# A change to a kernel

A Trainium2 kernel in Tile. Each change is traced through the code before it is run; then its result is given, and at the end why.

## The inputs

From the reference program:

~~~python
D_MODEL = 1024
BATCH = 1
SEQ = 1024
DEPTH = 1
DEC_BATCH = 1
DEC_SEQ = 32
PAST_LEN = 512
CHUNK = 64
Q_BLOCK = 128
PLE_DIM = 256
EPS = 1e-6
A_HEADS = D_MODEL // 128
A_DIM = 64
A_VDIM = 2 * A_DIM
R_HEADS = D_MODEL // 128
R_DK = 64
R_DV = 128
ROPE_BASE = 10000.0
D_FF = -(-8 * D_MODEL // (3 * 256)) * 256
IN_WIDTHS = (
    A_HEADS * 2 * A_DIM,
    A_HEADS * 2 * A_DIM,
    A_HEADS * A_VDIM,
    R_HEADS * R_DK,
    R_HEADS * R_DK,
    R_HEADS * R_DV,
    R_HEADS * R_DV,
    D_MODEL,
    D_MODEL,
)
IN_WIDTH = sum(IN_WIDTHS)
kernel_name = "diffattn_retention_gated_stream_step"
_drawn_inputs = setup_inputs
def setup_inputs(seed: int = 0) -> dict:
    key = jax.random.key(seed)
    ks = jax.random.split(key, 24)
    f32 = jnp.float32
    def nrm(k, shape, s):
        return jax.random.normal(k, shape, f32) * s
    def gain(k, shape):
        return 1.0 + 0.02 * jax.random.normal(k, shape, f32)
    return {
        "x_prompt": nrm(ks[0], (BATCH, SEQ, D_MODEL), 1.0),
        "x_sample": nrm(ks[1], (DEC_BATCH, DEC_SEQ, D_MODEL), 1.0),
        "cache_attn_k": nrm(ks[2], (DEPTH, DEC_BATCH, PAST_LEN, A_HEADS, 2 * A_DIM), 1.0),
        "cache_attn_v": nrm(ks[3], (DEPTH, DEC_BATCH, PAST_LEN, A_HEADS, A_VDIM), 1.0),
        "state_ret": nrm(ks[4], (DEPTH, DEC_BATCH, R_HEADS, R_DK, R_DV), 0.5),
        "p_prompt": nrm(ks[5], (DEPTH, BATCH, SEQ, PLE_DIM), 1.0),
        "p_sample": nrm(ks[6], (DEPTH, DEC_BATCH, DEC_SEQ, PLE_DIM), 1.0),
        "w_in": nrm(ks[7], (DEPTH, D_MODEL, IN_WIDTH), D_MODEL ** -0.5),
        "g_mix_norm": gain(ks[8], (DEPTH, D_MODEL)),
        "g_q_norm": gain(ks[9], (DEPTH, A_DIM)),
        "g_k_norm": gain(ks[10], (DEPTH, A_DIM)),
        "lam_q": nrm(ks[11], (DEPTH, 2, A_DIM), 0.1),
        "lam_k": nrm(ks[12], (DEPTH, 2, A_DIM), 0.1),
        "g_sub_norm": gain(ks[13], (DEPTH, A_VDIM)),
        "g_ret_norm": gain(ks[14], (DEPTH, R_HEADS, R_DV)),
        "w_o": nrm(ks[15], (DEPTH, D_MODEL, D_MODEL), D_MODEL ** -0.5),
        "g_ffn_norm": gain(ks[16], (DEPTH, D_MODEL)),
        "w_ff_gate": nrm(ks[17], (DEPTH, D_MODEL, D_FF), D_MODEL ** -0.5),
        "w_ff_up": nrm(ks[18], (DEPTH, D_MODEL, D_FF), D_MODEL ** -0.5),
        "w_ff_down": nrm(ks[19], (DEPTH, D_FF, D_MODEL), D_FF ** -0.5),
        "g_ple_norm": gain(ks[20], (DEPTH, D_MODEL)),
        "w_ple": nrm(ks[21], (DEPTH, PLE_DIM, D_MODEL), PLE_DIM ** -0.5),
        "w_ple_gate": nrm(ks[22], (DEPTH, D_MODEL, D_MODEL), D_MODEL ** -0.5),
    }
def setup_inputs(seed=0):
    import zlib
    import numpy as np
    out = dict(_drawn_inputs(seed))
    spreads = {}
    factors = {'g_q_norm': 6.523,
     'lam_k': 8.0,
     'g_sub_norm': 6.88,
     'g_ret_norm': 8.0,
     'g_ffn_norm': 4.478,
     'g_ple_norm': 8.0}
    for name, (base, spread) in spreads.items():
        noise = np.random.default_rng([zlib.crc32(name.encode()), seed]).standard_normal(out[name].shape)
        drawn = base * np.exp(spread * noise) if base else spread * noise
        out[name] = __import__('jax').numpy.asarray(drawn.astype(out[name].dtype))
    for name, factor in factors.items():
        out[name] = (out[name] * factor).astype(out[name].dtype)
    return out
~~~

## The kernel

This version passes the check below. Parts that the changes do not touch are left out, as marked.

~~~python
import math
from contextlib import ExitStack
import numpy as np
import concourse.bass as bass
import concourse.bass_isa as bass_isa
import concourse.tile as tile
from concourse import mybir
from concourse._compat import with_exitstack
F32 = mybir.dt.float32
F16 = mybir.dt.float16
BF16 = mybir.dt.bfloat16
I32 = mybir.dt.int32
AF = mybir.ActivationFunctionType
ALU = mybir.AluOpType
AX = mybir.AxisListType
PSUM = bass.MemoryType.PSUM
ABSMAX = bass_isa.ReduceOp.absmax
P = 128
D = 1024
KD = D // P
T = 1056
TP = 1024
TS = 32
NT = 9
H = 8
FF = 2816
NF = FF // P
PAST = 512
CH = 352
NCH = 3
NW = 4
WIDTH = (352, 352, 176, 176)
START = (0, 352, 704, 880)
NS = 13
EPS = 1e-6
LAM_INIT = 0.8 - 0.6 * math.exp(-0.3 * 0)
NEG = -3.0e38
LAG = 4
NQ = 6
FAR = 4
MARGIN = 0.3
def _f(x):
    return float(x)
LAT = 0.13
def V(n, f=1.0, x=0.0):
    return {"V": 0.07 + x + f * n / 960.0}
def S(n, x=0.0):
    return {"S": 0.1 + x + n / 1200.0}
def G(n, x=0.0):
    return {"G": 0.15 + x + 0.0021 * n}
def M(us):
    return {"M": us}
def DM(mb):
    return {"D": mb * 2.9}
def either(*ds):
    out = {}
    for d in ds:
        out.update(d)
    return out
class Flow:
    def __init__(self, buffers):
        self.free = {e: 0.0 for e in "MVSGD"}
        self.buffers = {k: [0.0] * n for k, n in buffers.items()}
        self.waiting = {k: [] for k in buffers}
        self.events, self.sleepers = {}, {}
        self.ready, self.n, self.now = [], 0, 0.0
    def add(self, gen, prio=0, at=None):
        self.n += 1
        self._step([gen, prio, self.n, self.now if at is None else at, None, False], None)
    def _step(self, c, value):
        while True:
# ... lines 72 to 112 left out
            elif kind == "prio":
                c[1] = key
            elif kind == "delay":
                c[3] += key
            elif kind == "wait":
# ... lines 118 to 121 left out
    def run(self):
        while self.ready:
            best = None
            for c in self.ready:
                for e, us in c[4].items():
                    start = max(c[3], self.free[e])
                    k = (start + 0.0 if len(c[4]) == 1 else start + 0.3 * us, c[1], c[2])
                    if best is None or k < best[0]:
                        best = (k, c, e, start, us)
            _, c, e, start, us = best
            self.ready.remove(c)
            self.free[e] = start + us
            c[3] = start + us + (0.0 if e == "M" else LAT)
            self._step(c, e)
        assert not self.sleepers and not any(self.waiting.values())
def iter_later(key, us):
    yield ("delay", us)
    yield ("put", key)
def drain(gen):
    spec = next(gen, None)
    while spec is not None:
        try:
            spec = gen.send(next(iter(spec)) if isinstance(spec, dict) else None)
        except StopIteration:
            return
@with_exitstack
def kernel_body(
# ... lines 149 to 164 left out
    cst: bass.AP,
    rows: bass.AP,
    dec: bass.AP,
    grn: bass.AP,
# ... lines 169 to 173 left out
):
    nc = tc.nc
    DT = tc.tile_pool
# ... lines 177 to 179 left out
    pw_d = dram.tile([KD, P, T], F32, name="pw_d")
    x1_d = dram.tile([KD, P, T], F32, name="x1_d")
    mix_d = dram.tile([H, P, 2, T], F16, name="mix_d")
    a_d = dram.tile([NF - NS, P, 2, T], F16, name="a_d")
    def sm(n, tag, bufs=2, dt=F32):
        return small.tile([P, n], dt, tag=tag, name=tag, bufs=bufs)
    def p2of(out, src, n, tag, norm=False):
        c = sm(n, tag + "c")
        yield V(n)
        nc.vector.tensor_scalar(out=c, in0=src, scalar1=1e-6 if tag == "gn" else 1e-36 if norm else 1e-18,
                                scalar2=1e36 if norm else 1e18, op0=ALU.max, op1=ALU.min)
        yield V(n)
        if norm:
            nc.vector.tensor_scalar(out=out.bitcast(I32), in0=c.bitcast(I32), scalar1=1, scalar2=0x7F800000,
                                    op0=ALU.logical_shift_right, op1=ALU.bitwise_and)
            return
        nc.vector.tensor_scalar(out=out.bitcast(I32), in0=c.bitcast(I32), scalar1=0x7F800000,
                                scalar2=None, op0=ALU.bitwise_and)
    cst_sb = const.tile([P, 3, P], F32, name="cst_sb")
# ... lines 199 to 202 left out
    neghalf = const.tile([P, 4], F32, name="neghalf")
    nc.vector.memset(neghalf, -0.5)
    gcol_sb = const.tile([P, 3, KD], F32, name="gcol_sb")
    gS = const.tile([P, 3, KD], F32, name="gS")
    gd = const.tile([P, 3], F32, name="gd")
    mixun = const.tile([P, H], F32, name="mixun")
# ... lines 209 to 211 left out
    def stage():
        return stg.tile([P, 2 * T], F32, tag="st", name="st")
    def wtile():
        return wpool.tile([P, 3 * NF * P], F16, tag="w", name="w")
    def spread_max(amax, n, tag, at_bank=None):
        if at_bank is None:
            yield ("wait", "id")
        key, pool = at_bank or ("o", ps_o)
        yield ("get", key)
        yield M(0.1)
        pt = pool.tile([P, 512], F32, tag=key, name="mt")
        nc.tensor.transpose(out=pt[0:n, 0:P], in_=amax, identity=id32)
        yield V(P)
        mc = sm(1, tag + "mc")
# ... lines 226 to 235 left out
    def weight_scale(amax, n, gi, tag, pool=True, norm=False, total=False, at_bank=None):
        p2 = sm(n, tag + "p2", 3)
        if total:
            if at_bank is None:
                yield ("wait", "id")
            key, psum = at_bank or ("o", ps_o)
            yield ("get", key)
            yield M(0.06)
            ps = psum.tile([P, 512], F32, tag=key, name="mt")[:, 0:1]
            nc.tensor.matmul(out=ps, lhsT=ones16, rhs=amax, start=True, stop=True)
            yield ("delay", 0.3 if at_bank else 0.0)
            yield from p2of(p2, ps, n, tag, norm)
            yield ("put", key)
# ... lines 249 to 270 left out
    def weight_scale_now(amax, n, gi, tag):
        g = weight_scale(amax, n, gi, tag)
        try:
            while True:
                next(g)
        except StopIteration as e:
            return e.value
    pending = []
    def step():
        if pending:
            pending.pop(0)()
    def norm_steps(acc, dg, tag, split, late=0, W=CH):
        pending.extend([lambda: None] * late)
        B = W // 4
        box = []
        def first():
            ps = pss.tile([P, 512], F32, tag="ss", name="ss")
# ... lines 288 to 299 left out
        def second():
            ps, d = box
            nc.tensor.matmul(out=ps[:, 0:W], lhsT=ones32[0:B], rhs=d[0:B], start=True, stop=True)
            split(ps[:, 0:W])
        pending.extend((first, second))
    def split_x(g, xhi, xlo, xf, k, rs, gi):
        nc.vector.scalar_tensor_tensor(out=g, in0=xf, scalar=gS[:, gi, k:k + 1], in1=rs, op0=ALU.mult, op1=ALU.mult)
        nc.scalar.copy(xhi, g)
        eng = nc.gpsimd if k % 2 else nc.vector
        eng.tensor_tensor(out=xlo, in0=g, in1=xhi, op=ALU.subtract)
    def square_sum(pool, xf, k0, k1, acc, W=CH):
        for k in range(k0, k1):
            sq = acc if k == 0 else pool.tile([P, W], F32, tag="sq", name="sq")
            nc.scalar.activation(sq, xf(k), AF.Square)
            if k:
                nc.vector.tensor_tensor(out=acc, in0=acc, in1=sq, op=ALU.add)
    ENG = {"V": nc.vector, "S": nc.scalar, "G": nc.gpsimd}
    def copy(e, out, in_):
        (nc.scalar.copy if e == "S" else ENG[e].tensor_copy)(out, in_)
    at = [0]
    def load_block_steps(src, w, b, gi, tag, rowf, out, tail=False, due=None, late=None, hold=None):
        yield ("get", "st")
        st = stage()[:, 0:KD * 256].rearrange("p (k c) -> p k c", k=KD)
# ... lines 323 to 329 left out
        else:
            yield DM(1.0)
            nc.sync.dma_start(out=st, in_=src)
            yield ("delay", 3.0)
        norm = rowf is None and not tail
        am4 = sm(4, "wam4", 3)
# ... lines 336 to 372 left out
    def split_block(w, b, st, s, sk, due=None):
# ... lines 374 to 395 left out
    def mm3(ps, wh, wl, ah, al, first, last):
        nc.tensor.matmul(out=ps, lhsT=wh, rhs=ah, start=first, stop=False)
        nc.tensor.matmul(out=ps, lhsT=wh, rhs=al, start=False, stop=False)
        nc.tensor.matmul(out=ps, lhsT=wl, rhs=ah, start=False, stop=last)
    def pair_tile():
        return wtile()[:, 0:KD * 1024].rearrange("p (k a c) -> p k a c", k=KD, a=2), [None, None]
    def load_pair(srcs, gi, tag, rowf=None):
        w, d = pair_tile()
        for b in range(2):
            drain(load_block_steps(srcs[b], w, b, gi, tag, rowf, d, True))
        return w, d
    with ExitStack() as pa:
        xh = xh_pool.tile([P, KD, 2, T], F16, tag="xh", name="xh")
        ca = pa.enter_context(DT(name="ca", bufs=1))
        xs = ca.tile([P, KD, 2 * TS], F16, name="xs")
        id16 = ca.tile([P, P], F16, name="id16")
        mrow = ca.tile([P, P], BF16, name="mrow")
        nc.vector.memset(mrow, 0.0)
        nc.vector.memset(mrow[0:1, 0:64], 1.0)
        mneg = ca.tile([P, 64], BF16, name="mneg")
        nc.vector.memset(mneg, 0.0)
        nc.vector.memset(mneg[0:1], NEG)
        dec_sb = ca.tile([P, H, 2], F32, name="dec_sb")
        gqk = ca.tile([P, 2, P], F32, name="gqk")
        qkp2 = ca.tile([P, 2], F32, name="qkp2")
        scs = ca.tile([P, 1], F32, name="scs")
        kun = ca.tile([P, 1], F32, name="kun")
        kbound = ca.tile([P, 1], F32, name="kbound")
        lam = ca.tile([P, 1], F32, name="lam")
        nlam = ca.tile([P, 1], F32, name="nlam")
        lsc = ca.tile([P, 1], F32, name="lsc")
        lun = ca.tile([P, 1], F32, name="lun")
        gsub = ca.tile([P, P], F32, name="gsub")
        mb_a = ca.tile([P, 1], F32, name="mb_a")
# ... lines 430 to 433 left out
        ps_s = pa.enter_context(DT(name="ps_s", bufs=1, space=PSUM))
        ps_o = pa.enter_context(DT(name="ps_o", bufs=3, space=PSUM))
        cs_sb = hp.tile([P, NT, 2, 32], F32, name="cs_sb")
        kT = hp.tile([P, 4, T], F16, name="kT")
        vh = hp.tile([P, NT, 2, P], F16, name="vh")
        oa = hp.tile([P, NQ, P], F32, name="oa")
        qk = hp.tile([P, NQ, P], F32, name="qk")
        qz = [hp.tile([P, P], F32, name="qz%d" % j) for j in range(2)]
        for j in range(2):
            nc.gpsimd.memset(qz[j][64:128], 0.0)
        S2 = hp.tile([P, 2, P], F32, name="S2")
        nc.gpsimd.memset(S2[64:128], 0.0)
        s02 = hp.tile([P, 2, P], F32, name="s02")
        suz = hp.tile([P, 4, P], F32, name="suz")
# ... lines 448 to 452 left out
        gsc = ca.tile([P, 3], F32, name="gsc")
        def const_a():
            yield DM(0.03)
            nc.sync.dma_start(out=gcol_sb, in_=gcol)
            yield ("delay", 2.0)
            yield V(24)
            ga_ = sm(3, "ga")
# ... lines 460 to 470 left out
        def const_c():
            yield DM(0.2)
            nc.sync.dma_start(out=cst_sb, in_=cst)
            yield ("delay", 2.0)
            yield ("set", "id")
            yield ("wait", ("x", 0))
            yield V(P)
            nc.vector.tensor_copy(id16, id32)
        def const_g():
            yield DM(0.03)
            nc.sync.dma_start(out=gb[0:1], in_=gbc[0:1])
            yield ("delay", 2.0)
            yield ("wait", "id")
            for j in range(2):
# ... lines 485 to 487 left out
                pt = ps_o.tile([P, 512], F32, tag="o", name="t")
                nc.tensor.matmul(out=pt, lhsT=ones32[0:1], rhs=gb[0:1, js], start=True, stop=True)
                yield S(512)
                nc.scalar.copy(gb[:, js], pt)
                yield ("put", "o")
            yield ("set", "gb")
        def const_b():
# ... lines 495 to 497 left out
            rows_sb = wk.tile([P, 3, P], F32, tag="th", name="th").rearrange("p a c -> p (a c)")
            lam_sb = wk.tile([P, 2, P], F32, tag="z", name="z", bufs=3)
            yield DM(0.33)
            nc.sync.dma_start(out=rows_sb, in_=rows)
            nc.sync.dma_start(out=lam_sb, in_=lamqk.rearrange("p a b c -> p a (b c)"))
            nc.sync.dma_start(out=dec_sb, in_=dec)
            yield ("delay", 2.0)
            yield V(24)
            nc.vector.tensor_scalar(out=gS[:, 1], in0=gS[:, 1], scalar1=0.25, scalar2=None, op0=ALU.mult)
# ... lines 507 to 565 left out
        def norm_x(i):
            R = P if i < NT - 1 else TS
# ... lines 568 to 579 left out
            nc.sync.dma_start(out=xf[0:R], in_=xN[i, 0:R])
            yield ("delay", 3.0)
            yield ("get", "p")
            yield S(D, 0.1)
            sq = pp_.tile([P, 1024], F32, tag="p", name="xsq")
# ... lines 585 to 599 left out
            for b in range(2):
                yield ("get", "o")
                yield M(0.45)
                pt = ps_o.tile([P, 512], F32, tag="o", name="t").rearrange("p (b c) -> p b c", b=4)[:, :, 0:R]
                for k in range(4):
                    nc.tensor.transpose(out=pt[:, k], in_=xf[0:R, (4 * b + k) * P:(4 * b + k + 1) * P], identity=id32[0:R, 0:R])
                if b:
                    yield ("put", "xc")
# ... lines 608 to 611 left out
                hi, lo = [xh[:, ks, a, i * P:i * P + P] if i < NT - 1 else xs[:, ks, a * TS:(a + 1) * TS] for a in range(2)]
                g = yield either(S(4 * R), V(4 * R))
                copy(g, hi, pt)
                yield V(4 * R)
                nc.vector.tensor_tensor(out=lo, in0=pt, in1=hi, op=ALU.subtract)
                yield ("put", "o")
            yield ("set", ("x", i))
        def project(w, ps, i, s):
            t0 = i * P
            if i < NT - 1:
                for k in range(KD):
# ... lines 623 to 625 left out
                    yield M(0.65)
                    xhi = xh[:, k, 0, t0:t0 + P]
                    nc.tensor.matmul(out=ps, lhsT=xhi, rhs=w[:, k, 0], start=(k == 0), stop=False)
                    nc.tensor.matmul(out=ps, lhsT=xhi, rhs=w[:, k, 1], start=False, stop=False)
                    nc.tensor.matmul(out=ps, lhsT=xh[:, k, 1, t0:t0 + P], rhs=w[:, k, 0], start=False, stop=(k == KD - 1))
                return
            for g in range(4):
# ... lines 633 to 640 left out
        def fold(i, ps):
# ... lines 642 to 645 left out
            su = wk.tile([P, 4, TS], F32, tag="su", name="su", bufs=1)
            psv = ps[:, 0:8 * TS].rearrange("p (g a c) -> p g a c", g=4, a=2)
            nc.scalar.copy(su, psv[:, :, 1])
            yield V(P)
            nc.vector.tensor_tensor(out=suz[:, :, 0:TS], in0=psv[:, :, 0], in1=su, op=ALU.add)
            yield M(0.5)
            for g in range(4):
                nc.tensor.transpose(out=ps[:, g * P:g * P + P], in_=suz[:, g], identity=id32)
            yield ("put", "su")
            return ps, "pj"
        def rms_small(ss, R, n, tag):
            yield G(0, 0.5 + 0.2 * n)
            r = sm(n, tag + "r", 6)
            nc.gpsimd.tensor_scalar(out=ss[0:R], in0=ss[0:R], scalar1=EPS, scalar2=None, op0=ALU.add)
            nc.gpsimd.tensor_tensor(out=r[0:R], in0=ss[0:R], in1=neghalf[0:R, 0:n], op=ALU.pow)
            return r
        def prep_head_a(h, w, e):
# ... lines 663 to 670 left out
            gr = hp.tile([P, P], F32, tag="grn", name="grn", bufs=2)
# ... lines 672 to 679 left out
        def cache_steps(h, dA, e):
# ... lines 681 to 686 left out
            nc.sync.dma_start(out=vc, in_=cv[h])
            yield ("delay", 6.0)
            am = sm(2, "cam")
            due = h * NT + NT - 1
            yield ("get", "p")
            sq = pp_.tile([P, 1024], F32, tag="p", name="csq").bitcast(BF16)
# ... lines 693 to 699 left out
            pt = ps_o.tile([P, 512], F32, tag="o", name="mt")[:, 0:2]
# ... lines 701 to 729 left out
            kcs = hp.tile([P, 4, PAST], F16, tag="kcs", name="kcs")
            vcs = hp.tile([P, 4, 2, P], F16, tag="vcs", name="vcs")
# ... lines 732 to 746 left out
        def attend(key, i, R, q4, sblocks, masked, vblocks, NK, sc_ap, do_ap):
# ... lines 748 to 750 left out
            for ms in ((0, 1),) if NK <= 512 else ((0,), (1,)):
                yield ("get", "sc")
                yield M(len(ms) * (2 * NK / 2400.0 + 0.03))
                ps = ps_s.tile([P, 1024], F32, tag="sc", name="sc")
                for m in ms:
                    for b0, n, kts in sblocks:
                        o = ps[0:R, 512 * ms.index(m) + b0:512 * ms.index(m) + b0 + n]
                        nc.tensor.matmul(out=o, lhsT=q4[:, m, 0:R], rhs=kts[:, m], start=True, stop=False)
                        if masked and b0 + n == NK:
                            nc.tensor.matmul(out=o[:, n - 64:n], lhsT=mrow[:, 0:R], rhs=mneg, start=False, stop=False)
                        nc.tensor.matmul(out=o, lhsT=q4[:, m, 0:R], rhs=kts[:, 2 + m], start=False, stop=True)
                if m:
                    yield ("put", "q4")
                    yield ("set", ("s",) + key)
                yield V(NK * len(ms))
                mc = slice(ms[0], m + 1)
                pv = ps[0:R, 0:512 * len(ms)].rearrange("p (m c) -> p m c", m=len(ms))[:, :, 0:NK] if NK <= 512 else ps[0:R, 0:NK]
                nc.vector.tensor_reduce(out=nm[0:R, mc], in_=pv, axis=AX.X, op=ALU.max, negate=True)
                g = yield either(V(1, 1.0, 0.06), G(1, 0.2))
                ENG[g].tensor_scalar(out=nb[0:R, mc], in0=nm[0:R, mc], scalar1=sc_ap[0:R], scalar2=None, op0=ALU.mult)
                for m in ms:
                    yield ("get", "p")
                    yield S(NK, 0.14)
                    pt = pp_.tile([P, 1024], F32, tag="p", name="p")
# ... lines 775 to 797 left out
            aT = wk.tile([P, 2, 8, P], F16, tag="aT", name="aT")
            for j0 in range(0, nb_, 4):
# ... lines 800 to 802 left out
                pt = ps_o.tile([P, 512], F32, tag="o", name="t").rearrange("p (b c) -> p b c", b=4)
                for j in js:
                    n = vblocks[j][0]
                    nc.tensor.transpose(out=pt[0:n, j - j0, 0:R], in_=pm[0][0:R, j * P:j * P + n], identity=id32[0:R, 0:R])
                if js[-1] == nb_ - 1:
                    yield ("put", "p")
                n, nj = vblocks[js[-1]][0], len(js)
                hi = aT[0:n, 0, j0:j0 + nj, 0:R]
                g = yield either(S(nj * R, 0.05), V(nj * R, 1.0, 0.06))
                if g == "S":
                    nc.scalar.activation(hi, pt[0:n, 0:nj, 0:R], AF.Copy, scale=lsc[0:n])
# ... lines 814 to 821 left out
            po = ps_o.tile([P, 512], F32, tag="o", name="po")[0:R, 0:P]
# ... lines 823 to 836 left out
            of = wk.tile([P, P], F32, tag="of", name="of")
# ... lines 838 to 840 left out
            sq = wk.tile([P, P], F32, tag="sqj", name="sqj", bufs=1)
# ... lines 842 to 848 left out
        def rotary(h, i, R, zr):
# ... lines 850 to 853 left out
            ta = wk.tile([P, 2, 2, 32], F32, tag="ta", name="ta")
# ... lines 855 to 857 left out
            tb = wk.tile([P, 2, 2, 32], F32, tag="tb", name="tb")
# ... lines 859 to 864 left out
        def values(h, i, R, ps, kv, zr, dA, e, buf, key):
            yield ("prio", -1)
            t0 = i * P
            yield S(P, 0.05)
            nc.scalar.activation(kv[0:R, 1], ps[0:R, 256:384], AF.Copy, scale=dA[1][0:R])
# ... lines 870 to 887 left out
        def unit_a(h, i, ps, dA, e):
            R, RT = P, P if i < NT - 1 else TS
            t0 = i * P
            yield ("wait", ("pa", h))
            if i == NT - 1:
# ... lines 893 to 897 left out
            z = wk.tile([P, 2, P], F32, tag="z", name="z", bufs=3)
            nc.scalar.activation(z[0:R], ps[0:R, 0:256], AF.Copy, scale=dA[0][0:R])
            yield ("get", "kv")
            kv = wk.tile([P, 2, P], F32, tag="kv", name="kv", bufs=3)
# ... lines 902 to 904 left out
            zr = wk.tile([P, P], F32, tag="zr", name="zr")
# ... lines 906 to 910 left out
            sq = wk.tile([P, 4, 64], F32, tag="sqz", name="sqz")
# ... lines 912 to 916 left out
            r = yield from rms_small(ss, R, 4, "qk")
            g = yield either(G(256), V(256))
            ENG[g].tensor_tensor(out=zg[0:R], in0=zg[0:R], in1=r[0:R].unsqueeze(2).broadcast_to([R, 4, 64]), op=ALU.mult)
            g = yield either(G(256), V(256))
            ENG[g].tensor_tensor(out=z[0:R], in0=z[0:R], in1=gqk[0:R], op=ALU.mult)
            yield ("wait", ("v", h, i))
            yield G(128)
            nc.gpsimd.tensor_tensor(out=kv[0:R, 0], in0=z[0:R, 1], in1=kun[0:R].broadcast_to([R, P]), op=ALU.mult)
            nc.sync.dma_start(out=kvo[h, t0:t0 + RT], in_=kv[0:RT])
            yield ("later", ("kv", 3.0))
            if i == NT - 1:
                yield V(P, 0.5)
                nc.vector.tensor_scalar(out=z[0:R, 1], in0=z[0:R, 1], scalar1=e["kre"][0:R], scalar2=None, op0=ALU.mult)
            yield ("get", "qst")
            yield S(384, 0.1)
            st = wk.tile([P, 6, 2, 64], F16, tag="qst", name="qst")
            zqk = z[0:R].rearrange("p a (m c) -> p a m c", m=2)
            sf = st[0:R].rearrange("p g a c -> p (g a) c")
            nc.scalar.copy(sf[:, 0:4:3], zqk[:, 0])
            nc.scalar.copy(st[0:R, 2:4], zqk[:, 1].unsqueeze(2).broadcast_to([R, 2, 2, 64]))
            yield V(384, 1.0, 0.07)
            nc.vector.tensor_tensor(out=sf[:, 1:3], in0=zqk[:, 0], in1=sf[:, 0:4:3], op=ALU.subtract)
            nc.vector.tensor_tensor(out=st[0:R, 4:6], in0=zqk[:, 1].unsqueeze(2).broadcast_to([R, 2, 2, 64]),
                                    in1=st[0:R, 2:4], op=ALU.subtract)
            yield ("put", "z")
            yield ("get", "o")
            yield M(0.336)
            pt = ps_o.tile([P, 1024], F16, tag="o", name="t")
            ptv = pt[:, 0:768].rearrange("p (g c) -> p g c", g=6)
            for g in range(6):
                nc.tensor.transpose(out=ptv[:, g, 0:R], in_=st[0:R, g].rearrange("p a c -> p (a c)"), identity=id16[0:R, 0:R])
            yield ("put", "qst")
            if h and i < NT - 1:
                yield ("wait", ("s", h - 1, NT - 2))
            g = yield either(V(512, 0.5), S(512, -0.09))
            copy(g, kT[:, :, t0:t0 + RT], ptv[:, 2:6, 0:RT])
            yield ("get", "q4")
            g = yield either(V(256, 0.5), S(256, -0.07))
            q4 = wk.tile([P, 2, P], F16, tag="q4", name="q4")
            copy(g, q4[:, :, 0:R], ptv[:, 0:2, 0:R])
            yield ("put", "o")
            if i < NT - 1:
                if i:
                    yield ("wait", ("k", h, i - 1))
                yield ("set", ("k", h, i))
                NK = t0 + P
                sblocks = [(b0, min(512, NK - b0), kT[:, :, b0:min(b0 + 512, NK)]) for b0 in range(0, NK, 512)]
                yield from attend((h, i), i, R, q4, sblocks, True, [(P, vh[:, j, 0], vh[:, j, 1]) for j in range(i + 1)],
                                  NK, scs, e["do_p"])
            else:
                sblocks = [(0, PAST, e["kcs"]), (PAST, TS, kT[:, :, t0:t0 + TS])]
                vblocks = [(P, e["vcs"][:, j, 0], e["vcs"][:, j, 1]) for j in range(4)]
                vblocks.append((P, vh[:, i, 0], vh[:, i, 1]))
                yield from attend((h, i), i, R, q4, sblocks, False, vblocks, PAST + TS, e["sc"], e["do_s"])
            yield ("put", "A")
            yield ("set", ("oa", h, i))
# ... lines 973 to 1006 left out
        def retention(h, i, R, vr, e, box):
# ... lines 1008 to 1010 left out
            pr = ps_o.tile([P, 512], F32, tag="o", name="pr")
            nc.tensor.transpose(out=pr[:, 0:P], in_=qk[:, (h * NT + i) % NQ], identity=id32)
            q0 = qz[(h * NT + i) % 2]
            g = yield either(V(128), S(128, -0.06))
            copy(g, q0[0:64], pr[64:128, 0:P])
            g = yield either(V(128), S(128, -0.06))
            qT = wk.tile([P, P], F32, tag="qT", name="qT")
            copy(g, qT, pr[:, 0:P])
            if h or i:
                yield ("wait", ("S",) + divmod(h * NT + i - 1, NT))
# ... lines 1021 to 1023 left out
            por = ps_o.tile([P, 512], F32, tag="o", name="por")[0:R, 0:P]
# ... lines 1025 to 1029 left out
            inn = wk.tile([P, P], F32, tag="inn", name="inn")
# ... lines 1031 to 1050 left out
        def unit_b(h, i, ps, dB, e):
            R, RT = P, P if i < NT - 1 else TS
            t0 = i * P
            yield ("wait", ("pb", h))
            hdB, smx = e["hdB"], e["smx"]
# ... lines 1056 to 1059 left out
            vr = wk.tile([P, P], F32, tag="vr", name="vr")
# ... lines 1061 to 1063 left out
            th = wk.tile([P, 3, P], F32, tag="th", name="th")
# ... lines 1065 to 1069 left out
            gu = wk.tile([P, P], F32, tag="gu", name="gu")
# ... lines 1071 to 1079 left out
            sq = wk.tile([P, P], F32, tag="sqj", name="sqj", bufs=1)
# ... lines 1081 to 1084 left out
            of = wk.tile([P, P], F32, tag="orf", name="orf", bufs=3)
            nc.vector.scalar_tensor_tensor(out=of[0:R], in0=por, scalar=r[0:R], in1=e["gr"][0:R], op0=ALU.mult, op1=ALU.mult)
            yield ("put", "o")
            g = yield either(G(P), V(P))
            ENG[g].tensor_tensor(out=of[0:R], in0=gu[0:R], in1=of[0:R], op=ALU.mult)
            yield V(P)
# ... lines 1091 to 1093 left out
            mx = wk.tile([P, P], F32, tag="mx", name="mx", bufs=3)
            nc.vector.scalar_tensor_tensor(out=mx[0:R], in0=th[0:R, 1], scalar=1.0, in1=oa[0:R, (h * NT + i) % NQ], op0=ALU.add, op1=ALU.mult)
            yield ("set", ("mx", h, i))
            yield ("put", "th")
            g = yield either(G(P), V(P))
            ENG[g].tensor_tensor(out=mx[0:R], in0=mx[0:R], in1=of[0:R], op=ALU.add)
            yield ("delay", 0.4)
            yield ("get", "o")
            yield M(0.12)
            pt = ps_o.tile([P, 512], F32, tag="o", name="t")
            nc.tensor.transpose(out=pt[:, 0:P], in_=mx, identity=id32)
            pt = pt[:, 0:RT]
            yield ("get", "mix")
            yield S(P, 0.05)
            mt = hp.tile([P, 2, P], F16, tag="mixT", name="mixT", bufs=4)
            nc.scalar.activation(mt[:, 0, 0:RT], pt, AF.Copy, scale=smx)
            yield V(P, 1.0, 0.06)
            nc.vector.scalar_tensor_tensor(out=mt[:, 1, 0:RT], in0=pt, scalar=smx, in1=mt[:, 0, 0:RT],
                                           op0=ALU.mult, op1=ALU.subtract)
            nc.sync.dma_start(out=mix_d[h, :, :, t0:t0 + RT], in_=mt[:, :, 0:RT])
            yield ("later", ("mix", 2.2))
            yield ("put", "o")
# ... lines 1116 to 1118 left out
            def steps(b0, b1):
                if b0 == 0:
                    yield ("get", "w")
                    res.extend(pair_tile())
                    yield ("set", ("wt", ab, h))
                yield ("wait", ("wt", ab, h))
                for b in range(b0, b1):
                    yield from load_block_steps(win[h, 2 * ab + b], res[0], b, 0, "wAB"[1 + ab], None, res[1],
                                                due=h * NT + ab * (LAG if h else 9))
                    yield ("set", ("w", ab, h, b))
# ... lines 1129 to 1134 left out
        def load_wo_0():
            yield ("get", "w")
            yield ("wait", "mixun")
            w, d = pair_tile()
            tail["wos"][0] = w, d
            for j in range(2):
                yield from load_block_steps(wo[j], w, j, None, "o", mixun, d)
            yield ("set", "wo0")
# ... lines 1143 to 1145 left out
            def late():
                if j == 0:
                    yield ("get", "w")
                    tail["wos"][1] = pair_tile()
                    yield ("set", "wo1")
                yield ("wait", "wo1")
                tail["wos"][1][1][j] = d[j]
                return tail["wos"][1][0]
# ... lines 1154 to 1157 left out
        def load_ple():
# ... lines 1159 to 1161 left out
            for n, (src, c, o) in enumerate(((pT, T, 0), (wple, D, 4 * T))):
# ... lines 1163 to 1166 left out
                nc.sync.dma_start(out=st, in_=src)
                yield ("delay", 2.0)
                am4 = sm(4, "wam4", 3)
                cuts = [(k, slice(c // 2 * j, c // 2 * (j + 1))) for k in range(2) for j in range(2)]
# ... lines 1171 to 1191 left out
        def ple(part):
            yield ("wait", "ple")
            pp16, wp16, pd = tail["ple"]
            for m in (2 * part,):
                for pair in (((m, 0), (m, 1)), ((m + 1, 0), (m + 1, 1)), ((m, 2), (m + 1, 2))):
                    for n, (j, c) in enumerate(pair):
                        yield ("get", "pj")
                        yield M(0.89)
                        pp = ps_j.tile([P, 512], F32, tag="pj", name="pj")[:, 0:CH]
# ... lines 1201 to 1203 left out
                        if n == 0:
                            yield ("get", "p")
                        g = yield either(S(CH), V(CH))
                        if n == 0:
                            pws = pp_.tile([P, 1024], F32, tag="p", name="pws")[:, 0:2 * CH].rearrange("p (a t) -> p a t", a=2)
# ... lines 1209 to 1219 left out
        def last_mix():
            for i in range(NT):
                yield ("wait", ("b", H - 1, i))
            nc.sync.dma_start(out=tail["mixs"][:, H - 1], in_=mix_d[H - 1])
        def stream():
# ... lines 1225 to 1233 left out
            for s in range(NT * H + LAG):
                at[0] = s
                h, i = divmod(s, NT)
                if h < H:
# ... lines 1238 to 1265 left out
                    ps = ps_j.tile([P, 512], F32, tag="pj", name="pj")
# ... lines 1267 to 1271 left out
                if s >= LAG:
# ... lines 1273 to 1278 left out
                    ps = ps_j.tile([P, 512], F32, tag="pj", name="pj")
                    yield from project(wBs[h][0], ps, i, s)
                    if (h, i) == (H - 1, NT - 1):
                        tail["mixs"] = xh_pool.tile([P, KD, 2, T], F16, tag="xh", name="mixs")
# ... lines 1283 to 1288 left out
            for part in range(4):
                flow.add(ple(part), 6)
        flow = Flow(dict(pj=3, sc=1, o=3, p=5, A=5, B=3, w=3, st=2, mix=4, z=3, kv=3, rot=2, sqz=2, qst=2, q4=2, aT=2, of=2,
                         ret=2, th=2, xc=3, su=1))
        flow.buffers["w"].pop()
# ... lines 1294 to 1299 left out
    def bank():
        return psb.tile([P, 512], F32, tag="ps", name="ps")[:, 0:CH]
    rf = const.tile([P, NF], F32, name="rf")
    HK = KD // 2
    A1, A2, A4, S1, S2, S3, S4 = range(7)
    T2, T3, T4 = range(3)
    with ExitStack() as pc:
        ap = pc.enter_context(DT(name="ap0", bufs=1))
        rows_a = [ap.tile([P, 2, T], F16, name="a%d" % j) for j in range(2)]
        def a_row(j):
            return rows_a[j if j < NS else j - NS]
        back, halves = [], {}
        def down_mm(ps, wt, js, c, first=True, last=True):
            cs = slice(c * CH, (c + 1) * CH)
            for j in js:
                a = back[j] if j < NF - NS else a_row(j)
                nc.tensor.matmul(out=ps, lhsT=wt[:, 0, j], rhs=a[:, 0, cs], start=(first and j == js[0]), stop=False)
                nc.tensor.matmul(out=ps, lhsT=wt[:, 1, j], rhs=a[:, 0, cs], start=False, stop=False)
                nc.tensor.matmul(out=ps, lhsT=wt[:, 2, j], rhs=a[:, 1, cs], start=False, stop=(last and j == js[-1]))
                if j == 5:
                    step()
        with ExitStack() as pw:
            tp = pw.enter_context(DT(name="tp", bufs=1, side="right"))
            tT = [tp.tile([P, 3, HK, 2, WIDTH[2 * p]], F16, name="tT%d" % p) for p in range(2)]
# ... lines 1324 to 1329 left out
            def span(c):
                return slice(START[c], START[c] + WIDTH[c])
            def bank_w(c):
                return psb.tile([P, 512], F32, tag="ps", name="ps")[:, 0:WIDTH[c]]
            def either_tt(n, out, in0, in1, op):
                g = yield either(V(n), G(n))
                ENG[g].tensor_tensor(out=out, in0=in0, in1=in1, op=op)
            ROWS = (1, 2)
            def parts16(key, out, src):
                p, name, k = key
                n, CW = ROWS[p], WIDTH[2 * p]
                yield S(n * CW, 0.05)
                nc.scalar.copy(out[0], src)
                yield from either_tt(n * CW, out[1], src, out[0], ALU.subtract)
                for j in range(n):
                    yield ("set", ("o", p, name, k + j))
            def sums(c, k):
                p, CW = c // 2, WIDTH[c]
                n = ROWS[p]
                W = n * CW
# ... lines 1350 to 1353 left out
                def row(ks):
                    return xh1[:, ks, 0, cs], xh1[:, ks, 1, cs]
                def tr(i):
                    return t[:, i, lo, 0], t[:, i, lo, 1]
# ... lines 1358 to 1379 left out
            def residual(c):
                p, odd = divmod(c, 2)
                CW = WIDTH[c]
                cs = span(c)
                xf = xc.tile([P, KD, CW], F32, tag="xf%d" % p, name="xf", bufs=2)
# ... lines 1385 to 1388 left out
                acc = wkb.tile([P, CH], F32, tag="acc", name="acc")[:, 0:n * CW]
                for m in range(KD):
# ... lines 1391 to 1401 left out
                    sq = wkb.tile([P, CH], F32, tag="sq", name="sq")[:, 0:n * CW] if m >= n else acc
# ... lines 1403 to 1407 left out
                yield ("get", "ss")
                yield ("delay", 2.0 if c + 1 < NW else 0.5)
                yield M(0.3)
                B = CW // 4
                ps = pss.tile([P, 512], F32, tag="ss", name="ss")
# ... lines 1413 to 1423 left out
                dg = wkb.tile([P, CH], F32, tag="dg", name="dg")[:, 0:CW]
                nc.vector.tensor_tensor(out=dg[0:B].rearrange("p (b c) -> p b c", b=4),
                                        in0=id32[0:B, 0:B].unsqueeze(1).broadcast_to([B, 4, B]),
                                        in1=r[0:B].unsqueeze(2).broadcast_to([B, 4, B]), op=ALU.mult)
                yield ("delay", 2.0 if c + 1 < NW else 0.5)
                yield M(0.5)
                nc.tensor.matmul(out=ps[:, 0:CW], lhsT=ones32[0:B], rhs=dg[0:B], start=True, stop=True)
# ... lines 1431 to 1444 left out
            def split(j, w, s, i, src):
                yield S(HK * P, 0.18)
                nc.scalar.activation(w[:, i, 0], src, AF.Copy, scale=s)
                yield ("delay", 0.4)
                yield V(HK * P, 1.0, 0.06)
                nc.vector.scalar_tensor_tensor(out=w[:, i, 1], in0=src, scalar=s, in1=w[:, i, 0], op0=ALU.mult, op1=ALU.subtract)
                yield ("set", ("gw", j, i))
            def comb_w(out, in0, in1, op):
                yield G(HK * P, 0.1)
                nc.gpsimd.tensor_tensor(out=out, in0=in0, in1=in1, op=op)
                yield ("delay", 0.6)
# ... lines 1456 to 1537 left out
            def gu_out(key, j, cs, pg, pu):
# ... lines 1539 to 1541 left out
                th = tp.tile([P, CH], F32, tag="th", name="th", bufs=2)[:, 0:CW]
# ... lines 1543 to 1555 left out
            def gu_sums(j, p):
                ca, cb = span(2 * p), span(2 * p + 1)
                CW = WIDTH[2 * p]
                def sn(tag):
                    return tp.tile([P, CH], F32, tag=tag, name=tag, bufs=2)[:, 0:CW]
                def product(n):
                    yield ("wait", ("pp", j, p, n))
                    yield ("delay", 0.25)
                    return banks[j, p, n]
                def comb(out, in0, ps, op=ALU.add):
                    yield V(CW, 1.0, 0.06)
                    nc.vector.tensor_tensor(out=out, in0=in0, in1=ps, op=op)
# ... lines 1568 to 1624 left out
            def stream_bc():
# ... lines 1626 to 1649 left out
                for j, p in [(0, 0), (1, 0), (0, 1), (1, 1)] + [(j, p) for j in range(2, NF) for p in range(2)]:
# ... lines 1651 to 1655 left out
                    if (j, p) == (2, 0):
                        pb.close()
                        ap = pc.enter_context(DT(name="ap1", bufs=1))
                        rows_a.extend(ap.tile([P, 2, T], F16, name="a%d" % n) for n in range(2, NS))
# ... lines 1660 to 1683 left out
        back.extend(ap.tile([P, 2, T], F16, name="b%d" % j) for j in range(NF - NS))
        x2 = xh_pool.tile([P, KD, T], F32, tag="xh", name="x2")
# ... lines 1686 to 1689 left out
        def down_out(ps, d, m, c):
            cs = slice(c * CH, (c + 1) * CH)
            nc.vector.scalar_tensor_tensor(out=x2[:, m, cs], in0=ps, scalar=d, in1=x2[:, m, cs], op0=ALU.mult, op1=ALU.add)
# ... lines 1693 to 1712 left out
        def norm2_sum(pool, c):
            acc = pool.tile([P, CH], F32, tag="acc", name="acc", bufs=1)
            square_sum(pool, lambda k: x2[:, k, c * CH:(c + 1) * CH], 0, KD, acc)
            return acc
        def norm2(pool, acc, xt, c):
            def split(rs):
                for k in range(KD):
                    split_x(pool.tile([P, CH], F32, tag="sq", name="sx"), xt[k // 4][:, k % 4, 0], xt[k // 4][:, k % 4, 1],
                            x2[:, k, c * CH:(c + 1) * CH], k, rs, 2)
            norm_steps(acc, lambda: pool.tile([P, CH], F32, tag="sq", name="dg"), "ne", split)
        def parts(t):
            return t.rearrange("p (k a c) -> p k a c", k=4, a=2)
# ... lines 1725 to 1749 left out
    with ExitStack() as pe:
        wb = pe.enter_context(DT(name="wbE", bufs=1))
        wk = pe.enter_context(DT(name="wkE", bufs=2))
        xts = [xt0] + [[parts(wb.tile([P, 8 * CH], F16, name="xh2_%d%d" % (c, j))) for j in range(2)] for c in (1, 2)]
        for c in range(NCH):
            cs = slice(c * CH, (c + 1) * CH)
            pws = wk.tile([P, KD, CH], F32, tag="pws", name="pws")
# ... lines 1757 to 1759 left out
            for m in range(KD):
# ... lines 1761 to 1765 left out
                for j in range(n):
# ... lines 1767 to 1773 left out
                    th = wk.tile([P, CH], F32, tag="th", name="th")[:, js]
                    nc.scalar.activation(th, ps, AF.Tanh, scale=hdp[:, m // 2:m // 2 + 1])
                    nc.vector.scalar_tensor_tensor(out=th, in0=th, scalar=1.0, in1=pws[:, m, js], op0=ALU.add, op1=ALU.mult)
                    yo = wk.tile([P, CH], F32, tag="yo", name="yo", bufs=3)[:, js]
# ... lines 1778 to 1809 left out
    def col(b, h, n):
        return w[:, :, b + n * h:b + n * h + n]
# ... lines 1812 to 1817 left out
    def cols(m, n):
        k = m.shape[0] // P
        return m.reshape(k, P, m.shape[1] // n, n).transpose(2, 1, 0, 3)
# ... lines 1821 to 1840 left out
_OUTS = [("yT", (KD, P, T)), ("kvo", (H, T, 2, P)), ("ro", (2, H, 64, P))]
def _assemble(yT, kvo, ro):
    y = yT.reshape(D, T).T
    kv = kvo.transpose(2, 1, 0, 3)
    c = np.ascontiguousarray
    return (c(y[:TP])[None], c(y[TP:])[None],
            c(kv[0, :TP])[None, None], c(kv[1, :TP])[None, None], c(ro[0])[None, None],
            c(kv[0, TP:])[None, None], c(kv[1, TP:])[None, None], c(ro[1])[None, None])
def kernel(**inputs):
# ... lines 1850 to 1855 left out
    for name, a in _layout(inputs).items():
        arrays[f"in_{name}_dram"] = a
        args.append(nc.dram_tensor(f"in_{name}_dram", a.shape, _mybir.dt.from_np(a.dtype), kind="ExternalInput").ap())
    for i, (_, shape) in enumerate(_OUTS):
        args.append(nc.dram_tensor(f"out_{i}_dram", shape, _mybir.dt.float32, kind="ExternalOutput").ap())
# ... lines 1861 to 1865 left out
~~~

## The check

Each version is built for the chip and then run in the instruction-level simulator with its race detector on. The run must end, and the outputs must be finite and agree with the reference within bounds. A version can fail by a data race, a semaphore race, a deadlock, NaN or inf, wrong values, a read of memory that it has not written, or a refusal by the build. The simulator fills memory that was never written with NaN and refuses most reads of bytes that still belong to an earlier tile. Tile gives a tile its slot at its first write; tiles of one tag take their slots in the order in which the code first writes them, while other ready work may be reordered; a deadlock over slots is found when the kernel is built.

## Change 1, to the kernel above

~~~diff
--- before.py
+++ after.py
@@ -52,6 +52,12 @@
     return {"M": us}
 def DM(mb):
     return {"D": mb * 2.9}
+def X(us):
+    return {"D": us}
+def xbar(tiles):
+    return 0.5 + 0.027 * tiles
+def landed(tiles):
+    return ("delay", 2.0 + 0.03 * tiles)
 def either(*ds):
     out = {}
     for d in ds:
@@ -939,22 +945,16 @@
             nc.vector.tensor_tensor(out=st[0:R, 4:6], in0=zqk[:, 1].unsqueeze(2).broadcast_to([R, 2, 2, 64]),
                                     in1=st[0:R, 2:4], op=ALU.subtract)
             yield ("put", "z")
-            yield ("get", "o")
-            yield M(0.336)
-            pt = ps_o.tile([P, 1024], F16, tag="o", name="t")
-            ptv = pt[:, 0:768].rearrange("p (g c) -> p g c", g=6)
-            for g in range(6):
-                nc.tensor.transpose(out=ptv[:, g, 0:R], in_=st[0:R, g].rearrange("p a c -> p (a c)"), identity=id16[0:R, 0:R])
-            yield ("put", "qst")
             if h and i < NT - 1:
                 yield ("wait", ("s", h - 1, NT - 2))
-            g = yield either(V(512, 0.5), S(512, -0.09))
-            copy(g, kT[:, :, t0:t0 + RT], ptv[:, 2:6, 0:RT])
             yield ("get", "q4")
-            g = yield either(V(256, 0.5), S(256, -0.07))
+            rows = st[0:RT].rearrange("p g a c -> p (g a c)")
             q4 = wk.tile([P, 2, P], F16, tag="q4", name="q4")
-            copy(g, q4[:, :, 0:R], ptv[:, 0:2, 0:R])
-            yield ("put", "o")
+            yield X(xbar(6 * RT // 16))
+            nc.sync.dma_start_transpose(out=q4[:, :, 0:RT], in_=rows[:, 0:256])
+            nc.sync.dma_start_transpose(out=kT[:, :, t0:t0 + RT], in_=rows[:, 256:768])
+            yield landed(6 * RT // 16)
+            yield ("put", "qst")
             if i < NT - 1:
                 if i:
                     yield ("wait", ("k", h, i - 1))
~~~

### Trace

1. The hunks.
- Hunk 1 adds `X`, `xbar` and `landed`. These are cost and delay values for `Flow` and touch no memory.
- Hunk 2, in `unit_a`, removes the PSUM tile `pt` (tag "o"), six TensorE transposes, and two copies into `kT` and `q4`. It adds two `nc.sync.dma_start_transpose` from `rows = st[0:RT]` (tag "qst", F16) into `q4[:, :, 0:RT]` (tag "q4") and `kT[:, :, t0:t0 + RT]`. It moves `("put", "qst")` behind the wait on `("s", h - 1, NT - 2)` and `("get", "q4")`.

2. The helpers. `X` returns key "D", which is in `"MVSGD"`. `landed` returns `("delay", ...)`, a kind that `_step` handles. For RT = 128, tiles = 6·128//16 = 48, cost 1.796, delay 3.44. For RT = 32, tiles = 12, cost 0.824, delay 2.36. Only the emission order depends on these numbers.

3. Are the new operands legal? The Trainium skill, page "DMA: Bandwidth & Descriptors", requires the following of a transposing DMA: an HWDGE queue, an SBUF destination, a 2-byte dtype, a partition count that is a multiple of 16, and 32-byte alignment.
- The queue is `nc.sync`, and `st`, `q4` and `kT` are F16 in SBUF.
- The source has 128 or 32 partitions.
- `rows[:, 256:768]` starts at byte 512.
- A `kT` row is 1056·2 = 2112 = 66·32 bytes. `t0` gives byte offsets 0, 256, ..., 2048.
- `q4` steps 256 bytes per block.

All five conditions hold. The same page warns of two transposing streams in flight together. Both new DMAs issue from `nc.sync`, one stream, and the printed code shows no other DMA transpose.

4. Shapes and contents. `st` is [128, 6, 2, 64], so 768 elements per row and 128 per group g.
- `rows[:, 0:256]` is groups 0 and 1, the old `ptv[:, 0:2]`.
- `rows[:, 256:768]` is groups 2 to 5, the old `ptv[:, 2:6]`.
- For i = 0 the counts are 128·256 into [128, 2, 128] and 128·512 into [128, 4, 128].
- For i = 8 they are 32·256 into [128, 2, 32] and 32·512 into [128, 4, 32] at columns 1024:1056.

The element counts agree. How a flat source is dealt out over the middle dimension of the output, the Trainium skill does not say, so the verdict does not rest on it. All twelve rows of `sf` are written before the DMA: 0 and 3 by the first copy, 1 and 2 by the first subtract, groups 2:4 and 4:6 by the other two instructions, over R = 128 partitions.

5. Who writes the bytes of `q4` that `attend` reads? `unit_a` sets `R, RT = P, P if i < NT - 1 else TS`, so R is 128 on every trip and RT falls to 32 at i = 8. The old write was `copy(g, q4[:, :, 0:R], ptv[:, 0:2, 0:R])`. The new write is `out=q4[:, :, 0:RT]`. Both calls of `attend` pass `R`, and the read is `lhsT=q4[:, m, 0:R]`.
- i = 0: written 0:128, read 0:128.
- i = 4: written 0:128, read 0:128.
- i = 7: written 0:128, read 0:128.
- i = 8: written 0:32 (bytes 0 to 63 of each 256-byte block), read 0:128.

At i = 8, `NK = PAST + TS = 544 > 512`, so `ms` is `(0,)` and then `(1,)`. The first matmul, block `(0, PAST, e["kcs"])` with `start=True`, loads `q4[:, 0, 0:128]` as its stationary operand. Columns 32:128, 192 bytes per partition, have no writer under this tile.

6. Does any printed line close the gap? `q4` is a fresh `wk.tile(..., tag="q4")` on each trip. The unit's only instructions between its allocation and `attend` are the two DMAs. No memset touches `q4`; the printed memsets cover `neghalf`, `mrow`, `mneg`, `qz` and `S2`. Lines 748 to 750 of `attend` are left out and are not guessed at. The printed lines of `attend` use `0:R` throughout, as in `o = ps[0:R, ...]`. The tag rotates (`q4=2` in `Flow`) over 72 tiles. If the slot was used by a prompt unit before, columns 32:128 still belong to that earlier tile. If not, they were never written. In both cases the matmul reads bytes that this tile has not written, first at h = 0, i = 8, whatever the schedule. The simulator refuses such a read of an earlier tile's bytes by a matmul like this one. Only a never-used slot would hold the NaN fill, and units i = 0 to 7 of head 0 fill the slots with full writes.

7. `kT`. The old copy wrote `kT[:, :, t0:t0 + RT]`, and the new DMA writes the same range. The reads are `kT[:, :, b0:min(b0 + 512, NK)]` with `NK = t0 + P`, and `kT[:, :, t0:t0 + TS]` for i = 8. For i = 4 the blocks are 0:512 and 512:640. The wait on `("k", h, i - 1)` puts every lower block's write earlier in the trace. For i = 8 the read 1024:1056 equals the write. The overwrite by head h still follows `("wait", ("s", h - 1, NT - 2))`, so it is emitted after the previous head's score matmuls, and Tile draws the write-after-read edge from that order. Each read range is covered by a write.

8. Waits that left with the removed block. `("get", "o")` and `("put", "o")` go as a pair, which frees PSUM slots. The TensorE read of `st` becomes a DMA read, traced after the ScalarE and VectorE writes of the same tile, so Tile orders it. `("put", "qst")` comes after both DMAs are emitted, so the next tile in that slot is traced later.

9. Can the longer hold of "qst" close a cycle? A unit now holds one of two "qst" slots while it waits for `("s", h - 1, 7)` and for "q4". Before, it held an "o" slot there. Suppose units (1, 0) and (1, 1) hold both slots while (0, 7) has not yet taken one. Then `("s", 0, 7)` would never be set and the assertion in `run` would fire. Unit (0, 7) starts two stream steps before (1, 0) and walks the same stages, so it is expected to ask first. For "q4", unit i takes a slot and then waits on `("k", h, i - 1)`, as before. The lines that fix priorities and queue order, in `stream` and `_step`, are left out. This cycle is possible only under an overtaking that the printed lines do not show.

10. Neighbours on the sync queue. The store `kvo[h, ...]` precedes the new DMAs in the unit. The `mix_d` stores and the weight loads of other units interleave with them. Each depends on instructions traced earlier, and no printed dependency points backwards. SBUF use does not grow.

11. Weighing. Build-time trouble would come first in time: a stuck `Flow` (step 9), or a refused transpose form. The printed constraints hold in step 3, and step 9 needs an unshown order, so both are only possible. The short write of `q4` in steps 5 and 6 is certain on every schedule. It is met at the sample tile of head 0, before any output comparison. The forecast is a refused read: `lhsT=q4[:, m, 0:R]` reaches columns 32:128, which still hold an earlier tile's data.

Verdict before the run: it reads memory that it has not written, or goes out of bounds (chance of passing: 4 in 100).

### Result

The version read memory that it had not written, or went out of bounds.

~~~text
RuntimeError: Attempt to read data for sbuf tensor q4_1848 (id: 382) accessed memory that's potentially conflicting with
  - q4_1459 (line 952, id: 312)
~~~

## Trying a fix

Steps 5 and 6 found this: `q4_1848` (id 382) is the short-written tile, and `q4_1459` (id 312, line 952) is the earlier tile whose bytes remain. `q4` needs all R columns; widening its transpose uses rows that `st` already has. `kT` keeps RT.

~~~diff
--- before.py
+++ after.py
@@ -949,9 +949,9 @@
                 yield ("wait", ("s", h - 1, NT - 2))
             yield ("get", "q4")
-            rows = st[0:RT].rearrange("p g a c -> p (g a c)")
+            rows = st[0:R].rearrange("p g a c -> p (g a c)")
             q4 = wk.tile([P, 2, P], F16, tag="q4", name="q4")
             yield X(xbar(6 * RT // 16))
-            nc.sync.dma_start_transpose(out=q4[:, :, 0:RT], in_=rows[:, 0:256])
-            nc.sync.dma_start_transpose(out=kT[:, :, t0:t0 + RT], in_=rows[:, 256:768])
+            nc.sync.dma_start_transpose(out=q4[:, :, 0:R], in_=rows[:, 0:256])
+            nc.sync.dma_start_transpose(out=kT[:, :, t0:t0 + RT], in_=rows[0:RT, 256:768])
             yield landed(6 * RT // 16)
             yield ("put", "qst")
~~~

At i = 8 the first transpose now takes 128 rows of `st`, all written, and fills `q4[:, :, 0:128]`, the range that `attend` reads. The second still takes 32 rows into columns 1024:1056. Tile count and space stay the same. The remaining risk is a hidden one: the order in which a transpose deals 256 or 512 source columns over the middle dimension, which would give wrong values. A pass is the likelier end. Chance of passing: 77 in 100.

The patched version passed the check.

The run confirms the patch: the refused read is gone, and the outputs agree with the reference in the simulator (the patched version was not run on a chip). It cures the fault and gives up nothing of the change. The source and destination edits were only run together. The estimate `xbar(6 * RT // 16)` could be mended too: at i = 8 it still counts RT rows for `q4`, though R are now moved.

## Why change 1 failed

The rule comes from the check: the simulator refuses most reads, through a tile, of bytes that still belong to an earlier tile in its slot, and this matmul's read is one of them. Before the change, `copy(g, q4[:, :, 0:R], ptv[:, 0:2, 0:R])` wrote every column that the score matmuls read.

On a chip (not run), the stale columns would feed score rows 32:128, and the printed `mix_d` store keeps only `0:RT`, so harm is unlikely. Left-out lines of `attend` keep this open.

The trace in hindsight. Step 5 decided it, and step 6 named the refused read.

Step 2's "Only the emission order depends on these numbers" is too narrow. `run` also chooses the engine `e` of an `either` step by its start time plus 0.3 times its cost, and the unit uses that choice in `ENG[g]`. This does not touch the cause.

Step 7 overstates: "The overwrite by head h still follows" the wait on `("s", h - 1, NT - 2)`. The guard is `if h and i < NT - 1`, so i = 8 skips it, in the original kernel and in the patched version alike.

Step 6's "first at h = 0, i = 8" and its filled slots rested on left-out `stream` lines. The message confirms an earlier `q4` owner but gives no head. Step 9 also rested on left-out lines.

The build accepted the transposes and `Flow` finished, with the longer "qst" hold also in the patched version. Its pass also settles step 4's layout doubt, in the simulator only.

To carry over. When a write into a tile is replaced, compare its extent with the later reads that depend on it on every kind of trip, above all on a short one, where two bounds such as `R` and `RT` stop being equal.
